# A change to a kernel

A Trainium2 kernel in raw Bass. Each change is traced through the code before it is run; then its result is given, and at the end why.

## The inputs

From the reference program:

~~~python
D_MODEL = 1024
BATCH = 1
SEQ = 512
DEPTH = 2
DEC_BATCH = 1
DEC_SEQ = 32
PAST_LEN = 128
CHUNK = 64
N_EVEN = (DEPTH + 1) // 2
N_ODD = DEPTH // 2
EPS = 1e-6
NEG_INF = -1e30
A_WIDTH = D_MODEL // 2
A_CONV = 3
B_HEADS = 8
B_KV_HEADS = 2
B_HEAD_DIM = 64
IDX_HEADS = 8
IDX_DIM = 32
TOPK_MAX = 256
Q_BLOCK = 128
REL_BUCKETS = 32
REL_MAX_DIST = 128
RNN_WIDTH = D_MODEL
RNN_BLOCKS = 8
RNN_BLOCK = RNN_WIDTH // RNN_BLOCKS
C_CONV = 4
RG_C = 8.0
MEM_LEN = 256
X_HEADS = 4
X_HEAD_DIM = D_MODEL // X_HEADS
D_FF = 2816
F_CONV = 3
EVEN_SIZES = (A_WIDTH, A_WIDTH, A_WIDTH, B_HEADS * B_HEAD_DIM, B_KV_HEADS * B_HEAD_DIM,
              B_KV_HEADS * B_HEAD_DIM, IDX_HEADS * IDX_DIM, IDX_DIM, IDX_HEADS)
EVEN_IN = 3 * A_WIDTH + B_HEADS * B_HEAD_DIM + 2 * B_KV_HEADS * B_HEAD_DIM + IDX_HEADS * IDX_DIM + IDX_DIM + IDX_HEADS
EVEN_OUT = A_WIDTH + B_HEADS * B_HEAD_DIM
kernel_name = "hybrid_streaming_conv_dsa_rglru_step"
~~~

The reference program's inputs, by name, type and shape:

~~~text
x_prompt: float32 [1, 512, 1024]
x_sample: float32 [1, 32, 1024]
cache_b_k: float32 [1, 1, 128, 2, 64]
cache_b_v: float32 [1, 1, 128, 2, 64]
cache_b_kidx: float32 [1, 1, 128, 32]
state_a_conv: float32 [1, 1, 2, 512]
state_c_conv: float32 [1, 1, 3, 1024]
state_c_h: float32 [1, 1, 1024]
state_ffn_conv: float32 [2, 1, 2, 2816]
cache_mem_k: float32 [2, 1, 256, 4, 256]
cache_mem_v: float32 [2, 1, 256, 4, 256]
mem_prompt: float32 [1, 256, 1024]
rel_table: float32 [32, 8]
g_mix: float32 [2, 1024]
w_in_even: float32 [1, 1024, 2600]
a_conv_w: float32 [1, 3, 512]
b_q_norm: float32 [1, 64]
b_k_norm: float32 [1, 64]
w_out_even: float32 [1, 1024, 1024]
w_in_odd: float32 [1, 1024, 2048]
c_conv_w: float32 [1, 4, 1024]
c_conv_b: float32 [1, 1024]
c_w_a: float32 [1, 8, 128, 128]
c_b_a: float32 [1, 1024]
c_w_i: float32 [1, 8, 128, 128]
c_b_i: float32 [1, 1024]
c_lambda: float32 [1, 1024]
w_out_odd: float32 [1, 1024, 1024]
g_mem: float32 [2, 1024]
g_x: float32 [2, 1024]
w_xq: float32 [2, 1024, 1024]
w_xk: float32 [2, 1024, 1024]
w_xv: float32 [2, 1024, 1024]
x_q_norm: float32 [2, 256]
x_k_norm: float32 [2, 256]
w_xo: float32 [2, 1024, 1024]
g_ffn: float32 [2, 1024]
w_up: float32 [2, 1024, 5632]
f_conv_w: float32 [2, 3, 2816]
f_conv_b: float32 [2, 2816]
w_down: float32 [2, 2816, 1024]
~~~

## The kernel

This version passes the check below. Parts that the changes do not touch are left out, as marked.

~~~python
import math
from contextlib import ExitStack
import numpy as np
import concourse.bass as bass
from concourse import mybir
P = 128
PROMPT, GAP, SAMPLE = 512, 4, 32
SS = PROMPT + GAP
T = SS + SAMPLE
H = T // 2
D, KT = 1024, 8
PAST = 128
DEPTH = 2
HEADS, HD, IDX_HEADS, IDX_DIM = 8, 64, 8, 32
XHEADS, MEM = 4, 256
FF_T, HALF_T = 22, 11
KEYS = PROMPT + PAST + SAMPLE
EPS = 1e-6
NEG = -1e30
TAKEN = -3e38
CHUNK_MAX = HALF_T * P
F32 = mybir.dt.float32
F32R = mybir.dt.float32r
BF16 = mybir.dt.bfloat16
# ... lines 25 to 33 stand in the diff
    PAR[_name] = (_at, _n)
    _at += _n
PAR_COLS = _at
A_TILES = 4
EVEN_HEAD = 9
ODD = [("key", 0), ("conv", 0), ("conv", 1), ("conv", 2), ("key", 1), ("conv", 3), ("key", 2), ("conv", 4), ("key", 3),
       ("conv", 5), ("key", 4), ("conv", 6), ("key", 5), ("conv", 7), ("key", 6), ("gate", 0), ("key", 7)] + [
# ... lines 41 to 44 left out
PHASES = [("in_even", EVEN_HEAD + 5 * A_TILES, 1024), ("mv0", 8, 1024), ("out_even", 8, 1024),
          ("xq0", 8, 1024), ("xo0", 8, 1024),
          ("up0a", 22, 1024), ("down0a", 8, CHUNK_MAX), ("up0b", 22, 1024), ("down0b", 8, CHUNK_MAX),
          ("odd", 24, None), ("mv1", 8, 1024), ("out_odd", 8, 1024),
          ("xq1", 8, 1024), ("xo1", 8, 1024),
          ("up1a", 22, 1024), ("down1a", 8, CHUNK_MAX), ("up1b", 22, 1024), ("down1b", 8, CHUNK_MAX)]
C0, T0, COLS = {}, {}, []
_c = _t = 0
for _name, _n, _cols in PHASES:
    C0[_name], T0[_name] = _c, _t
    COLS += ODD_COLS if _cols is None else [_cols] * _n
    _c += _n
    _t += {"mv0": 2, "mv1": 2}.get(_name, _n)
N_CHUNKS, N_EVICTS = _c, _t
# ... lines 59 to 65 stand in the diff
TOPK_TILES = [1, 2, 3, 4]
SC_OFF = {1: 0, 2: 256, 3: 640, 4: 1152}
MB_OFF = {0: 0, 1: 128, 2: 384, 3: 768, 4: 1280}
BIAS_OFF = {0: 384, 1: 256, 2: 128, 3: 0, 4: 256}
IDX_GROUPS = [(j, half) for j in TOPK_TILES for half in range(2)]
TOPK_ROUNDS = [(j, r) for j in TOPK_TILES for r in range(QTILES[j][4])]
UNITS = [(j, n, t) for j in range(5) for t in range(4) for n in range(2)]
PAIRS = len(UNITS) // 2
STD_USES = [("n", 0), ("m", 0)] + [("h", u) for u in range(9)] + [("n", 1)] + [("h", u) for u in range(9, 13)] + [
    ("n", 2), ("n", 3), ("k", 0), ("k", 1), ("n", 4)] + [("h", u) for u in range(13, 17)] + [("n", 5)]
# ... lines 76 to 81 stand in the diff
class Steps:
    def __init__(self):
        self.base, self.local = 0, 0
    def next(self):
        self.local += 1
        return self.base + self.local
    def enter(self, i, per_turn):
# ... lines 89 to 93 left out
def build(nc, a, o, scratch, bands):
    ctx = ExitStack()
    with ctx:
# ... lines 97 to 103 left out
        def pack(start, limit, items):
            out = []
            for name, shape, dt in items:
                out.append(at(name, shape, dt, start))
                start += size(shape, dt)
            assert start <= limit, (items[0][0], start, limit)
            return out
        tile_b = size([P, T], F32)
        X_AT = 16512
        XHL_AT = X_AT + KT * T * 4
        HHL_AT = XHL_AT + 2 * KT * T * 4
        HALF_B = size([P, HALF_T, T], F32)
        W_AT = HHL_AT + 2 * HALF_B
        C_AT = W_AT + 6 * CHUNK_MAX * 4
        END = 229344
        X = at("X", [P, KT, T], F32, X_AT)
        XH, XL = pack(XHL_AT, HHL_AT, [("XH", [P, KT, T], F32R), ("XL", [P, KT, T], F32R)])
        HH, HL = pack(HHL_AT, W_AT, [("HH", [P, HALF_T, T], F32R), ("HL", [P, HALF_T, T], F32R)])
        HTAIL, LTAIL = HHL_AT + KT * T * 4, HHL_AT + HALF_B + KT * T * 4
        WRAW = pack(W_AT, C_AT, [("WRAW0", [P, CHUNK_MAX], F32), ("WRAW1", [P, CHUNK_MAX], F32)])
        WHI = pack(W_AT + 2 * CHUNK_MAX * 4, C_AT, [("WHI0", [P, CHUNK_MAX], F32R), ("WHI1", [P, CHUNK_MAX], F32R)])
        WLO = pack(W_AT + 4 * CHUNK_MAX * 4, C_AT, [("WLO0", [P, CHUNK_MAX], F32R), ("WLO1", [P, CHUNK_MAX], F32R)])
        consts = [("RSTD", [P, T], F32), ("PR", [P, PAR_COLS], F32), ("CST", [P, 512], F32), ("CSTB", [P, 256], BF16),
# ... lines 127 to 135 stand in the diff
                                           ("CV", [P, 2, D], F32)])
        MRAW = at("MRAW", [P, 8, MEM], F32, M_AT)
        SQ, SQA, STD = pack(S_AT, END, [("SQ", [P, 2, T], F32), ("SQA", [P, T], F32), ("STD", [P, T], F32)])
        S2 = S_AT + size([P, 2, T], F32) + 2 * tile_b
        IQ, KI, WQ = pack(M_AT + 8192, M_AT + 2 * 8192, [("IQ", [P, 2, T], F32), ("KI", [P, KEYS], F32), ("WQ", [P, 5, 8], F32)])
        QT, KTT, VF, VT, SC, MB, M8 = pack(S2, END, [
            ("QT", [P, 4, T], F32), ("KTT", [P, KEYS], F32), ("VF", [P, T], F32), ("VT", [P, 6, P], F32),
            ("SC", [P, 1312], F32), ("MB", [P, 1440], BF16), ("M8", [P, 8], F32)])
        EB = at("EB", [P, 8, 512], F32, M_AT + 2 * 8192)
        BT, OH, RT, MSQ = pack(M_AT + 2 * 8192, S_AT, [("BT", [8, 640], F32), ("OH", [32, 640], F32),
                                                       ("RT", [32, 8], F32), ("MSQ", [P, 8, MEM], F32)])
# ... lines 147 to 150 left out
        KWB = at("KWB", [P, T], F32, HTAIL + 2208)
        PTS = at("PTS", [P, 2, 2, 4, 4, P], F32, XHL_AT)
        MH = [at("MH0", [P, 8, MEM], F32R, HHL_AT + A_TILES * T * 4), at("MH1", [P, 8, MEM], F32R, M_AT + 2 * 8192)]
# ... lines 154 to 164 left out
        XHf, HHf, MHf = XH[:].bitcast(F32), HH[:].bitcast(F32), [m[:].bitcast(F32) for m in MH]
        WHIf = [w[:].bitcast(F32) for w in WHI]
        PS = nc.alloc_psum_tensor("PS", [P, 2, 2, 512], F32)
        AX = nc.alloc_psum_tensor("AX", [P, 4, 512], F32)
        PSB = PS[:].rearrange("p s h n -> p (s h) n")
        def score_bank(s, h):
            return PS[:, s % 2, h, :] if s else AX[:, 2 + h, :]
        def sem(name):
            return ctx.enter_context(nc.semaphore(name))
        raw_landed = [sem("raw_landed0"), sem("raw_landed1")]
        hi_done, lo_done, chunk_done, evicted = sem("hi_done"), sem("lo_done"), sem("chunk_done"), sem("evicted")
        par_landed, cst_landed, bias_in_landed = sem("par_landed"), sem("cst_landed"), sem("bias_in_landed")
        x_landed = [sem(f"x_landed{i}") for i in range(KT // 2)]
        mem_landed, kv_landed, cache_landed, out_stored = sem("mem_landed"), sem("kv_landed"), sem("cache_landed"), sem("out_stored")
# ... lines 179 to 184 stand in the diff
        rmt_done, rmc_ready, mh_ready, ml_ready = sem("rmt_done"), sem("rmc_ready"), sem("mh_ready"), sem("ml_ready")
        band_mm, band_vec, ki_ready, wt_done, wq_ready = sem("band_mm"), sem("band_vec"), sem("ki_ready"), sem("wt_done"), sem("wq_ready")
        vt_mm, vt_ready, idx_mm, relu_done, idx_sum = sem("vt_mm"), sem("vt_ready"), sem("idx_mm"), sem("relu_done"), sem("idx_sum")
        r2_ready, yc_tap = sem("r2_ready"), sem("yc_tap")
        mb_ready, yc_ready, yh_even, yl_even = sem("mb_ready"), sem("yc_ready"), sem("yh_even"), sem("yl_even")
        qk_done, lg_ready, exp_done, p_ready = sem("qk_done"), sem("lg_ready"), sem("exp_done"), sem("p_ready")
        pt_done, pt_read, pv_done = sem("pt_done"), sem("pt_read"), sem("pv_done")
        xs_done, xnm, xexp, xp, xt_done = sem("xs_done"), sem("xnm"), sem("xexp"), sem("xp"), sem("xt_done")
        xt_read, xpv_done, xyh, xyl = sem("xt_read"), sem("xpv_done"), sem("xyh"), sem("xyl")
        gb_ready, gconv0, gconv, gelu_done = sem("gb_ready"), sem("gconv0"), sem("gconv"), sem("gelu_done")
        hh_ready, hl_ready = sem("hh_ready"), sem("hl_ready")
        lam_a, lam_v, rconv0, rx_ready = sem("lam_a"), sem("lam_v"), sem("rconv0"), sem("rx_ready")
        rxh, rxl, gates_read = sem("rxh"), sem("rxl"), sem("gates_read")
        ig_used, decay_ready, root_ready, scanned, last_kept = sem("ig_used"), sem("decay_ready"), sem("root_ready"), sem("scanned"), sem("last_kept")
        gelu2, ry, ryh, ryl = sem("gelu2"), sem("ry"), sem("ryh"), sem("ryl")
        k1_sq, k1_sum, k1_mm, k1_std, k1_out = sem("k1_sq"), sem("k1_sum"), sem("k1_mm"), sem("k1_std"), sem("k1_out")
        def par(name, i=0, n=1):
            if isinstance(i, int):
                return PR[:, PAR[name][0] + i:PAR[name][0] + i + n]
            return PR[:, bass.ds(i + PAR[name][0], n)]
        def logits(u):
            return LG[u % 6 // 3][:, u % 3, :]
        def halves(ap):
            return ap.rearrange("p (h n) -> p h n", h=2)
# ... lines 209 to 213 left out
        def _(sp):
            def load(c, src, cols, parity):
                if not isinstance(c, int) or c >= 2:
                    sp.wait_ge(lo_done, c * 2 - 2)
                sp.dma_start(WRAW[parity][:, 0:cols], src).then_inc(raw_landed[parity], 16)
            def stream(ph, first=0, last=None):
                c0 = C0[ph] + first
                with sp.Fori(0, ((LEN[ph] if last is None else last) - first) // 2) as i:
                    for k in range(2):
                        load(i * 2 + (c0 + k), a["w_" + ph][i * 2 + (first + k)], COLS[c0 + k], (c0 + k) % 2)
# ... lines 224 to 241 stand in the diff
            sp.dma_start(VT[:, 4, :], a["cache_v"]).then_inc(kv_landed, 16)
            stream("in_even", 3, EVEN_HEAD)
            sp.wait_ge(band_vec, 2)
            sp.dma_start(scratch, BT[:]).then_inc(band_out, 16)
            sp.wait_ge(band_out, 16)
            rows = bass.AP(tensor=scratch.tensor, offset=P - 1, ap=[[640, HEADS], [-1, P], [1, 512]])
            sp.dma_start(bands, rows).then_inc(band_out, 16)
            stream("in_even", EVEN_HEAD, EVEN_HEAD + 4)
            sp.wait_ge(band_out, 32)
            sp.dma_start(EB[:], bands.rearrange("h p x -> p h x")).then_inc(band_in, 16)
            n = 0
            stream("in_even", EVEN_HEAD + 4)
            sp.wait_ge(hn_out, HN0["in_even"] + 5)
# ... lines 255 to 259 left out
            sp.wait_ge(out_stored, 16 * n)
            stream("mv0")
            sp.wait_ge(yc_ready, A_TILES)
            n += store(o["a_state"], AST[:])
            stream("out_even")
            for l in range(DEPTH):
# ... lines 266 to 274 left out
                sp.wait_ge(*((yl_even, A_TILES + 5) if l == 0 else (chunk_done, C0["out_odd"])))
                sp.dma_start(CK[:], a["cache_mk"][l]).then_inc(cache_landed, 16)
                sp.dma_start(CV[:], a["cache_mv"][l]).then_inc(cache_landed, 16)
                sp.wait_ge(*((hn_out, HN0["mk0"] + 4) if l == 0 else (k1_out, 2)))
                n += store(o["mem_k"][l], MK[:])
                sp.wait_ge(evicted, T0[f"mv{l}"] + 2)
                n += store(o["mem_v"][l], MV[:])
                stream(f"xo{l}")
                if l == 0:
                    sp.wait_ge(out_stored, 16 * n)
                    sp.wait_ge(xs_done, 5)
                    sp.wait_ge(xpv_done, 5)
                    sp.dma_start(MRAW[:], a["mem"]).then_inc(mem_landed, 16)
# ... lines 288 to 290 left out
                sp.wait_ge(gb_ready, FF_T * (l + 1))
                n += store(o["f_state"][l], FST[:])
                sp.wait_ge(out_stored, 16 * n)
            for m in range(KT):
                sp.wait_ge(evicted, T0["down1b"] + m + 1)
                n += store(o["y"][:, m, :], X[:, m, :])
            sp.wait_ge(out_stored, 16 * n)
        @block.gpsimd
        def _(pool):
            def lo(c, cols, parity, halved=False):
                cuts = parts(None, cols, halved)
                for n, first, last in cuts:
                    pool.wait_ge(hi_done, c * 2 + n)
                    pool.tensor_tensor(WLO[parity][:, first:last], WRAW[parity][:, first:last], WHIf[parity][:, first:last],
                                       ALU.subtract).then_inc(lo_done, 2 // len(cuts))
# ... lines 306 to 312 stand in the diff
                    unused_columns(A_TILES, KT)
                halved = c in IN_HALVES
                stop = min(x for x in (C0["out_even"], C0["odd"], C0["mv1"], N_CHUNKS) if x > c)
                pair, n = COLS[c:c + 2], 0
                while c + 2 * n + 2 <= stop and COLS[c + 2 * n:c + 2 * n + 2] == pair and all(
                        (c + 2 * n + k in IN_HALVES) == halved for k in range(2)):
                    n += 1
                if n == 0:
                    lo(c, COLS[c], c % 2, halved)
# ... lines 322 to 329 left out
        def _(act):
            def hi(c, parity, cols, turn):
                act.wait_ge(raw_landed[parity], turn * 16 + 16)
                if not isinstance(c, int) or c >= 2:
                    act.wait_ge(chunk_done, c - 1)
                cuts = parts(c if isinstance(c, int) else None, cols)
                for _, first, last in cuts:
                    act.activation(WHI[parity][:, first:last], WRAW[parity][:, first:last],
                                   ACT.Copy).then_inc(hi_done, 2 // len(cuts))
            def ahead(c):
                if c + 2 < N_CHUNKS:
                    hi(c + 2, c % 2, COLS[c + 2], (c + 2) // 2)
            def norm_tile(norm, m, k):
                g, g0 = GAIN[norm]
                if not isinstance(m, int) or 8 * norm + m >= 2:
                    act.wait_ge(sq_summed, m + (8 * norm - 1))
                act.activation(XH[:, m, :], X[:, m, :], ACT.Copy, scale=par(g, m + g0)).then_inc(xh_ready, 1)
                act.activation(SQ[:, k, :], X[:, m, :], ACT.Square).then_inc(sq_ready, 1)
# ... lines 348 to 351 left out
            def std(norm):
                act.wait_ge(ssq_done, norm + 1)
                std_free(("n", norm))
                act.activation(halves(STD[:]), AX[:, 0:2, 0:H], ACT.Sqrt, bias=par("eps")).then_inc(std_ready, 1)
            def head_square(u, src, ready):
                act.wait_ge(evicted, ready)
                if u:
                    act.wait_ge(hn_mm, u)
                dst = SQ[:, 0, :] if u < 5 else SQ[:, :, 0:MEM] if src.shape[-1] == MEM else SQ[:]
                act.activation(dst, src, ACT.Square).then_inc(hn_sq, 1)
            def head_std(u, memory):
# ... lines 363 to 365 left out
                act.activation(out, src, ACT.Sqrt, bias=par("eps")).then_inc(hn_std, 1)
            def residual(ph):
                norm, c0, t0 = FEEDS.get(ph), C0[ph], T0[ph]
                def tile(m, k):
                    if norm is not None:
                        act.wait_ge(evicted, m + (t0 + 1))
                        norm_tile(norm, m, k)
                with act.Fori(0, LEN[ph] // 2 - 1) as i:
                    for k in range(2):
                        c = c0 + 2 + k
                        hi(i * 2 + c, c % 2, COLS[c], i + c // 2)
                        tile(i * 2 + k, k)
                for m in (LEN[ph] - 2, LEN[ph] - 1):
                    ahead(c0 + m)
                    tile(m, m % 2)
            def memory_high(l, m):
                if m == 0:
                    act.wait_ge(mem_landed, 16 * (l + 1))
# ... lines 384 to 406 stand in the diff
            act.wait_ge(evicted, t0 + 3)
            act.activation(KI[0:96, 0:PROMPT], KWB[0:96, 0:PROMPT], ACT.Copy)
            act.activation(KI[0:96, PROMPT + PAST:KEYS], KWB[0:96, SS:T], ACT.Copy)
            act.activation(KI[96:128, 0:PROMPT], KWB[0:32, 0:PROMPT], ACT.Copy)
            act.activation(KI[96:128, PROMPT + PAST:KEYS], KWB[0:32, SS:T], ACT.Copy).then_inc(ki_ready, 1)
            ahead(c0 + 3)
# ... lines 413 to 426 left out
            def conv_high(t):
                act.wait_ge(yc_ready, t + 1)
                act.activation(HH[:, t, :], YC[:], ACT.Copy).then_inc(yh_even, 1)
            def conv_tap(t):
                act.wait_ge(evicted, t0 + EVEN_HEAD + 5 * t + 3)
                act.activation(YC[:], UB[:, 4:552], ACT.Copy, scale=par("a_w", 3 * t + 2)).then_inc(yc_tap, 1)
                act.wait_ge(yc_tap, 2 * t + 1)
                act.activation(UB[:, SS + 2:SS + 4], par("a_hist", 4 * t, 2), ACT.Copy).then_inc(yc_tap, 1)
            act.wait_ge(std_read, 1)
            act.activation(R2[:], RSTD[:], ACT.Square).then_inc(r2_ready, 1)
# ... lines 437 to 464 left out
            def evict_pt(u):
# ... lines 466 to 471 left out
                if j < 4:
                    src = AX[:, u % 2, 0:kb * P].rearrange("p (k q) -> p k q", q=P)
                    act.activation(PTS[:, j % 2, n, 0:kb, t, :], src, ACT.Copy).then_inc(pt_read, 1)
                else:
                    act.activation(PTS[:, j % 2, n, 0, t, 0:nq], AX[:, u % 2, 0:nq], ACT.Copy)
                    act.activation(PTS[0:32, j % 2, n, 1, t, 0:nq], AX[0:32, u % 2, P:P + nq], ACT.Copy).then_inc(pt_read, 1)
            def evict_o(j):
# ... lines 479 to 481 left out
                act.activation(HH[:, 4:8, q0:q0 + nq], src, ACT.Copy).then_inc(yh_even, 1)
            for p in range(PAIRS + 4):
                if p < PAIRS:
                    for u in (2 * p, 2 * p + 1):
# ... lines 486 to 488 left out
                        act.activation(logits(u)[0:nq, 0:nk], logits(u)[0:nq, 0:nk], ACT.Exp, scale=-1.0,
                                       bias=STAT[0:nq, 0, u:u + 1], accum_out=STAT[0:nq, 1, u:u + 1]).then_inc(exp_done, 1)
# ... lines 491 to 496 left out
            def cross(l):
# ... lines 498 to 501 left out
                def exponentials(s):
# ... lines 503 to 506 left out
                    for i in range(4):
                        act.activation(px[0:nq, i, :], score_bank(s, i // 2)[0:nq, 256 * (i % 2):256 * (i % 2) + 256],
                                       ACT.Exp, scale=1.0 / 16, bias=STAT[0:nq, 2, 4 * s + i:4 * s + i + 1],
                                       accum_out=STAT[0:nq, 3, 4 * s + i:4 * s + i + 1]).then_inc(xexp, 1)
# ... lines 511 to 518 left out
                for s in range(1, 7):
                    if s < 5:
                        exponentials(s)
                    if s < 6:
# ... lines 523 to 526 left out
                        if XUNITS[v] < 4:
                            act.activation(PTX[:, v % 2, :, :], AX[:, 0:2, :], ACT.Copy).then_inc(xt_read, 1)
# ... lines 529 to 540 left out
            def ffn_up(l, half):
# ... lines 542 to 544 left out
                def tile(f, between):
                    act.wait_ge(gb_ready, f + (q0 + 1))
                    act.activation(YB[:], GB[:, 4:552], ACT.Identity, scale=par("f_w", f * 3 + (3 * q0 + 2)),
                                   bias=par("f_b", f + q0)).then_inc(gconv0, 1)
# ... lines 549 to 551 left out
                    act.wait_ge(evicted, f * 2 + (t0 + 2))
                    act.activation(HH[:, f, :], H32[:], ACT.Copy).then_inc(hh_ready, 1)
# ... lines 554 to 562 left out
            def softplus():
                act.activation(SP[:], par("lam", 0, 8), ACT.Abs).then_inc(lam_a, 1)
                act.wait_ge(lam_a, 1)
                act.activation(SP[:], SP[:], ACT.Exp, scale=-1.0).then_inc(lam_a, 1)
            def odd_layer():
                c0, t0 = C0["odd"], T0["odd"]
                def first_tap(m):
                    act.wait_ge(evicted, t0 + ODD.index(("conv", m)) + 1)
                    act.activation(RB[:, m, :], RCV[:, 4:552], ACT.Identity, scale=par("c_w", 4 * m + 3),
                                   bias=par("c_b", m)).then_inc(rconv0, 1)
                    act.wait_ge(rconv0, 2 * m + 1)
                    act.activation(RCV[:, SS + 1:SS + 4], par("c_hist", 4 * m, 3), ACT.Copy).then_inc(rconv0, 1)
                def conv_high(m):
                    act.wait_ge(rx_ready, m + 1)
                    act.activation(HH[:, m, :], RB[:, m, :], ACT.Copy).then_inc(rxh, 1)
                def gate_tanh(m):
                    act.wait_ge(chunk_done, c0 + [GATES_BEHIND.get(item) for item in ODD].index(m) + 1)
                    act.activation(halves(RA[m]), AX[:, 0:2, 0:H], ACT.Tanh, scale=0.5,
                                   bias=HB[:, m:m + 1]).then_inc(gates_read, 1)
                    if m:
                        act.wait_ge(ig_used, m)
                    act.activation(halves(RIG), AX[:, 2:4, 0:H], ACT.Tanh, scale=0.5,
                                   bias=HB[:, 8 + m:9 + m]).then_inc(gates_read, 1)
                def decay(m):
                    act.wait_ge(gates_read, 2 * m + 2)
                    act.activation(RU[:, m, :], RA[m], ACT.Tanh, scale=SP[:, m:m + 1], bias=SP[:, m:m + 1]).then_inc(decay_ready, 1)
                    act.wait_ge(decay_ready, 2 * m + 1)
                    act.activation(RA[m], RA[m], ACT.Exp, scale=NSP[:, m:m + 1], bias=NSP[:, m:m + 1]).then_inc(decay_ready, 1)
                def roots(q):
                    act.wait_ge(decay_ready, 8 * q + 8)
                    act.activation(RU[:, 4 * q:4 * q + 4, :], RU[:, 4 * q:4 * q + 4, :], ACT.Sqrt, scale=0.25).then_inc(root_ready, 1)
                def key_square(hd):
                    act.wait_ge(evicted, MKT[1][2 * hd + 1] + 1)
                    if hd:
                        act.wait_ge(k1_sum, hd)
                    act.activation(SQ[:, :, 0:MEM], MK[:, 2 * hd:2 * hd + 2, :], ACT.Square).then_inc(k1_sq, 1)
                def key_std(p):
                    act.wait_ge(k1_mm, p + 1)
                    std_free(("k", p))
                    act.activation(STD[:, 0:512], odd_key_mean(p), ACT.Sqrt, bias=par("eps")).then_inc(k1_std, 1)
                def gelu(m):
                    act.wait_ge(evicted, t0 + ODD.index(("gate", m)) + 1)
                    act.activation(RG[:, m, :], RG[:, m, :], ACT.Gelu_apprx_tanh).then_inc(gelu2, 1)
                    act.wait_ge(scanned, m + 1)
                    act.activation(HST[:, m, :], RB[:, m, PROMPT - 1:T:T - PROMPT], ACT.Copy).then_inc(last_kept, 1)
                def out_high(m):
                    act.wait_ge(ry, m + 1)
                    act.activation(HH[:, m, :], RB[:, m, :], ACT.Copy).then_inc(ryh, 1)
# ... lines 611 to 664 left out
        def _(pe):
            def product(out, wh, wl, xh, xl, start, stop):
                for w, xs, first, last in ((wh, xh, start, False), (wh, xl, False, False), (wl, xh, False, stop)):
                    for dst, x in zip(out, xs):
                        ins = pe.matmul(dst, w, x, start=first, stop=last)
                return ins
# ... lines 671 to 680 stand in the diff
                    if ready is not None:
# ... lines 682 to 688 stand in the diff
                    ins = behind()
                ins.then_inc(chunk_done, 1)
            def linear(ph, kt, rh, rl, ready, base, behind_first=None, first=0):
                c0, t0, n = C0[ph], T0[ph], LEN[ph]
                for m in (0, 1):
                    chunk(c0 + m, (c0 + m) % 2, t0 + m, (t0 + m) % 2, kt, rh, rl, ready if m == 0 else None, base)
                    if m == 0 and behind_first:
                        behind_first()
                with pe.Fori(1, n // 2) as i:
                    for k in range(2):
                        chunk(i * 2 + (c0 + k), (c0 + k) % 2, i * 2 + (t0 + k), (t0 + k) % 2, kt, rh, rl)
            def mean_square(norm):
                pe.wait_ge(sq_summed, 8 * norm + 8)
                if HN_BEFORE[norm]:
                    pe.wait_ge(hn_std, HN_BEFORE[norm])
                for i in range(2):
                    ins = pe.matmul(AX[:, i, 0:H], ONES_D, SQA[:, i * H:(i + 1) * H], start=True, stop=True)
                ins.then_inc(ssq_done, 1)
            def head_mean(u):
                if u < 5:
                    pe.wait_ge(hn_sq, u + 1)
                    cuts, src, ones = [(0, H), (H, T)], SQ[:, 0, :], ONES_B
                else:
                    pe.wait_ge(hn_sum, u - 4)
                    cuts = [(0, MEM)] if 5 <= u < 9 else [(0, H), (H, T)]
                    src, ones = SQA[:], ONES_X
                if u:
                    pe.wait_ge(hn_std, u)
                if u < 5:
                    pe.wait_ge(relu_done, u + 1)
                for i, (lo_, hi_) in enumerate(cuts):
                    ins = pe.matmul(AX[:, i, 0:hi_ - lo_], ones, src[:, lo_:hi_], start=True, stop=True)
# ... lines 721 to 727 stand in the diff
                q0, nq, k0, nk, _ = QTILES[j]
# ... lines 729 to 734 stand in the diff
                    pe.wait_ge(hn_std, s)
                pe.wait_ge(relu_done, s)
                for i in range(4):
# ... lines 738 to 757 stand in the diff
                even_chunk(4 + u, lambda: index_group(u))
                if u == 0:
                    pe.wait_ge(relu_done, 1)
                    for i, (q0, nq) in enumerate([(0, P), (P, P), (2 * P, P), (3 * P, P), (SS, SAMPLE)]):
                        ins = pe.transpose(AX[0:nq, 3, 8 * i:8 * i + 8], KWB[96:104, q0:q0 + nq], IDENT[96:104, 96:104])
                    ins.then_inc(wt_done, 1)
                head_mean(u)
            def key_chunk(l, m, halfway=None):
                c, t = MKC[l][m], MKT[l][m]
                chunk(c, c % 2, t, t % 2, KT, MH[l], ML[l], ml_ready if m == 0 else None, 8 * l, halfway=halfway)
            def values_up():
# ... lines 769 to 771 left out
                pe.transpose(AX[0:32, 2, 0:P], VF[:, SS:T], IDENT).then_inc(vt_mm, 1)
# ... lines 773 to 783 left out
            def memory_values(l):
                for ch in range(2):
                    t = T0[f"mv{l}"] + ch
                    pe.wait_ge(evicted, t - 1)
                    for q in range(4):
# ... lines 789 to 798 left out
                        ins.then_inc(chunk_done, 1)
# ... lines 800 to 804 left out
            pe.wait_ge(evicted, T0["mv0"] + 2)
# ... lines 806 to 853 left out
            def cross(l):
# ... lines 855 to 857 left out
                def scores(s):
# ... lines 859 to 861 left out
                    if s == 1:
                        pe.wait_ge(evicted, t0 + 8)
# ... lines 864 to 933 left out
            def odd_layer():
# ... lines 935 to 944 left out
                def key_mean(p):
# ... lines 946 to 948 left out
                    pe.matmul(odd_key_mean(p), ONES_X, SQA[:, 0:512], start=True, stop=True).then_inc(k1_mm, 1)
                for i, (kind, m) in enumerate(ODD):
# ... lines 951 to 955 left out
                    else:
                        chunk(c, c % 2, t, t % 2, KT, XH, XL, xl_ready if i == 1 else None, 8 * norm,
                              halfway=(lambda: mean_square(norm)) if i == 1 else None,
# ... lines 959 to 977 left out
        def _(dve):
# ... lines 979 to 982 left out
            def norm_tile(norm, m, k):
                g, g0 = GAIN[norm]
                dve.wait_ge(xh_ready, m + (8 * norm + 1))
                dve.scalar_tensor_tensor(XL[:, m, :], X[:, m, :], par(g, m + g0), XHf[:, m, :], ALU.mult,
                                         ALU.subtract).then_inc(xl_ready, 1)
                dve.wait_ge(sq_ready, m + (8 * norm + 1))
                if not isinstance(m, int) or 8 * norm + m:
                    dve.wait_ge(sq_summed, m + 8 * norm)
                dve.tensor_tensor(SQA[:], SQA[:], SQ[:, k, :], ALU.add).then_inc(sq_summed, 1)
            def zero_sum(norm):
                if norm:
                    dve.wait_ge(ssq_done, norm)
                    dve.wait_ge(hn_out, HN_BEFORE[norm])
                link(dve.memset(SQA[:], 0.0))
            def rstd(norm):
                dve.wait_ge(std_ready, norm + 1)
                dve.reciprocal(RSTD[:], STD[:]).then_inc(std_read, 1)
                dve.wait_ge(std_read, STD_USES.index(("n", norm)) + 1)
            def evict(c, t, slot, dst, wait=True):
                dve.wait_ge(chunk_done, c + 1)
                dve.tensor_tensor(halves(dst), PS[:, slot, :, 0:H], halves(RSTD[:]), ALU.mult).then_inc(evicted, 1)
            def head_sum(u, cols):
                dve.wait_ge(hn_sq, u + 1)
                dve.wait_ge(hn_out, u)
                dve.tensor_tensor(SQA[:, 0:cols], SQ[:, 0, 0:cols], SQ[:, 1, 0:cols], ALU.add).then_inc(hn_sum, 1)
            def head_rstd(u, cols):
                dve.wait_ge(hn_std, u + 1)
                if 0 < u < 5:
                    dve.wait_ge(hn_out, u)
                dve.reciprocal(SQA[:, 0:cols], STD[:, 0:cols]).then_inc(std_read, 1)
                dve.wait_ge(std_read, STD_USES.index(("h", u)) + 1)
            def memory_low(l, m):
# ... lines 1015 to 1029 stand in the diff
            dve.tensor_tensor(MSQ[:, 0, :], MSQ[:, 0, :], MSQ[:, 1, :], ALU.add).then_inc(msum_ready, 1)
            c0, t0 = C0["in_even"], T0["in_even"]
            def even(i, dst):
# ... lines 1033 to 1047 stand in the diff
            dve.tensor_copy(BT[:, 512:640], AX[0:8, 2, 0:128]).then_inc(band_vec, 1)
            for m in range(4, 8):
                memory_low(0, m)
            rounds = list(TOPK_ROUNDS)
            def topk(n):
                for _ in range(min(n, len(rounds))):
                    j, r = rounds.pop(0)
# ... lines 1055 to 1061 left out
            def index_sum(s):
# ... lines 1063 to 1066 left out
                for i in range(4):
# ... lines 1068 to 1070 left out
                    else:
                        dve.scalar_tensor_tensor(out, RL[0:nq, i, 0:nk], w, out, ALU.mult, ALU.add).then_inc(idx_sum, 1)
# ... lines 1073 to 1075 left out
            for u in range(5):
                even(4 + u, QT[:, u + 1, :] if u < 3 else (YC[:], VF[:])[u - 3])
                if u == 0:
                    dve.wait_ge(wt_done, 1)
                    scale = float(IDX_HEADS * IDX_DIM) ** -0.5
                    dve.tensor_scalar(WQ[:, 0:4, :], AX[:, 3, 0:32].rearrange("p (j h) -> p j h", j=4), scale, None, ALU.mult)
                    dve.tensor_scalar(WQ[0:32, 4, :], AX[0:32, 3, 32:40], scale, None, ALU.mult).then_inc(wq_ready, 1)
# ... lines 1083 to 1085 left out
                if u < 4:
                    dve.scalar_tensor_tensor(QT[:, u, :], QT[:, u, :], GQ[:, 0:1], SQA[:], ALU.mult, ALU.mult).then_inc(hn_out, 1)
# ... lines 1088 to 1093 left out
            def key_tile(l, m):
                dve.wait_ge(chunk_done, MKC[l][m] + 1)
                dve.tensor_tensor(MK[:, m, :], PS[:, MKT[l][m] % 2, 0, 0:MEM], RM[:], ALU.mult).then_inc(evicted, 1)
# ... lines 1097 to 1099 left out
                    ins = dve.scalar_tensor_tensor(MK[:, 2 * hd + d, :], MK[:, 2 * hd + d, :], par("xk", 2 * l + d),
                                                   SQA[:, 0:MEM], ALU.mult, ALU.mult)
                ins.then_inc(hn_out, 1)
            def memory_values(l, ch):
                dve.wait_ge(chunk_done, C0[f"mv{l}"] + 4 * ch + 4)
# ... lines 1105 to 1107 left out
                ins.then_inc(evicted, 1)
            def last_columns(ap):
                return ap.rearrange("p (s n) -> p s n", s=2)[:, :, 34:36]
            def conv_low(t):
                dve.wait_ge(yh_even, t + 1)
                dve.tensor_tensor(HL[:, t, :], YC[:], HHf[:, t, :], ALU.subtract).then_inc(yl_even, 1)
                dve.wait_ge(yl_even, t + 1)
            for t in range(A_TILES):
# ... lines 1116 to 1118 left out
                dve.wait_ge(chunk_done, c0 + i + 1)
                dve.tensor_tensor(halves(CB[:]), PS[:, (t0 + i) % 2, :, 0:H], halves(R2[:]), ALU.mult).then_inc(evicted, 1)
# ... lines 1121 to 1130 left out
                dve.wait_ge(chunk_done, c0 + i + 3)
                dve.wait_ge(evicted, t0 + i + 2)
                slot = (t0 + i + 2) % 2
                dve.tensor_tensor(AST[:, t, :].rearrange("p (s n) -> p s n", s=2), last_columns(PS[:, slot, 1, H - 72:H]),
                                  last_columns(CB[:, T - 72:T]), ALU.mult)
                dve.tensor_tensor(halves(UB[:, 4:552]), PS[:, slot, :, 0:H], halves(CB[:]), ALU.mult).then_inc(evicted, 1)
# ... lines 1137 to 1146 left out
                dve.wait_ge(evicted, t0 + i + 5)
# ... lines 1148 to 1211 left out
                        ins = dve.scalar_tensor_tensor(QX[:, 2 * hd + d, :], QX[:, 2 * hd + d, :], par("xq", 2 * l + d),
                                                       SQA[:], ALU.mult, ALU.mult)
# ... lines 1214 to 1274 left out
                    dve.tensor_copy(GB[:, SS + 2:SS + 4], par("f_hist", f * 4 + 4 * q0, 2)).then_inc(gb_ready, 1)
                    dve.wait_ge(gconv0, f + (q0 + 1))
                    link(dve.scalar_tensor_tensor(YB[:], GB[:, 3:551], par("f_w", f * 3 + (3 * q0 + 1)), YB[:], ALU.mult, ALU.add))
                    dve.scalar_tensor_tensor(YB[:], GB[:, 2:550], par("f_w", f * 3 + 3 * q0), YB[:], ALU.mult,
                                             ALU.add).then_inc(gconv, 1)
# ... lines 1280 to 1359 left out
                        ins = dve.scalar_tensor_tensor(MK[:, 4 * p + i, :], MK[:, 4 * p + i, :], par("xk", 2 + i % 2),
                                                       SQA[:, MEM * (i // 2):MEM * (i // 2) + MEM], ALU.mult, ALU.mult)
# ... lines 1362 to 1452 left out
def kernel(**inputs):
# ... lines 1454 to 1482 left out
        "f_w": cat([taps(w) for w in f["f_conv_w"]], 1), "f_b": cat([cols(b) for b in f["f_conv_b"]], 1),
# ... lines 1484 to 1509 left out
    odd = _chunks(f["w_in_odd"][0], KT)
# ... lines 1511 to 1521 left out
    ins = {k: nc.dram_tensor(f"in_{k}", v.shape, mybir.dt.from_np(v.dtype), kind="ExternalInput").ap()
           for k, v in arrays.items()}
# ... lines 1524 to 1546 left out
~~~

## The check

Each version is built for the chip and then run in the instruction-level simulator with its race detector on. The run must end, and the outputs must be finite and agree with the reference within bounds. A version can fail by a data race, a semaphore race, a deadlock, NaN or inf, wrong values, a read of memory that it has not written, or a refusal by the build. The simulator fills memory that was never written with NaN and refuses most reads of bytes that still belong to an earlier tile.

## Change 1, to the kernel above

~~~diff
--- before.py
+++ after.py
@@ -25,9 +25,9 @@
 ALU = mybir.AluOpType
 ACT = mybir.ActivationFunctionType
 AXX = mybir.AxisListType.X
-PAR_FIELDS = [("g_mix", 16), ("g_x", 16), ("g_ffn", 16), ("g_mem", 16), ("xq", 4), ("xk", 4), ("bq", 1),
+PAR_FIELDS = [("eps", 1), ("g_mix", 16), ("g_x", 16), ("g_ffn", 16), ("g_mem", 16), ("xq", 4), ("xk", 4), ("bq", 1),
               ("bk", 1), ("a_w", 12), ("c_w", 32), ("c_b", 8), ("ba", 8), ("bi", 8), ("lam", 8),
-              ("f_w", 132), ("f_b", 44), ("a_hist", 16), ("c_hist", 32), ("f_hist", 176), ("h0", 8), ("eps", 1)]
+              ("f_w", 132), ("f_b", 44), ("a_hist", 16), ("c_hist", 32), ("f_hist", 176), ("h0", 8)]
 PAR = {}
 _at = 0
 for _name, _n in PAR_FIELDS:
@@ -59,7 +59,7 @@
 MK_AT = [[("in_even", EVEN_HEAD + 5 * (_m // 2) + 1 + 2 * (_m % 2)) for _m in range(8)], [("odd", ODD.index(("key", _m))) for _m in range(8)]]
 MKC = [[C0[_p] + _i for _p, _i in _row] for _row in MK_AT]
 MKT = [[T0[_p] + _i for _p, _i in _row] for _row in MK_AT]
-IN_HALVES = {*range(C0["in_even"] + EVEN_HEAD, C0["mv0"] + 8), *range(C0["odd"], C0["out_odd"] + 2)}
+IN_HALVES = {C0["in_even"], C0["in_even"] + 1, *range(C0["in_even"] + EVEN_HEAD, C0["mv0"] + 8), *range(C0["odd"], C0["out_odd"] + 2)}
 def parts(c, cols, halved=False):
     return [(1, 0, 512), (2, 512, cols)] if halved or c in IN_HALVES else [(2, 0, cols)]
 QTILES = [(128 * j, 128, 0, 128 * (j + 1), 0 if j == 0 else 16) for j in range(4)] + [(SS, SAMPLE, PROMPT, PAST + SAMPLE, 5)]
@@ -76,6 +76,9 @@
 HN0 = {"in_even": 0, "mk0": 5, "xq0": 9, "xq1": 13}
 READS = {"in_even": 0, "xq0": 1, "up0a": 2, "odd": 3, "xq1": 4, "up1a": 5}
 FEEDS = {"out_even": 1, "xo0": 2, "down0b": 3, "out_odd": 4, "xo1": 5}
+THIRD_SLOT = 2
+POOL_TILES = (6, 7)
+PAR_FIRST = PAR["bq"][0]
 XUNITS = [0, 1, 2, 4, 3]
 HN_BEFORE = [0, 9, 13, 13, 13, 17]
 GAIN = [("g_mix", 0), ("g_x", 0), ("g_ffn", 0), ("g_mix", 8), ("g_x", 8), ("g_ffn", 8)]
@@ -127,9 +130,9 @@
                   ("RM", [P, MEM], F32), ("RMC", [P, 2], F32), ("SP", [P, 8], F32), ("NSP", [P, 8], F32),
                   ("SPT", [P, 4, 8], F32), ("HB", [P, 16], F32), ("GQ", [P, 1], F32),
                   ("FST", [P, FF_T, 4], F32), ("AST", [P, 4, 4], F32), ("CSTATE", [P, 8, 6], F32),
-                  ("HST", [P, 8, 2], F32), ("STAT", [P, 4, 40], F32)]
+                  ("HST", [P, 8, 2], F32), ("STAT", [P, 4, 40], F32), ("WARM", [P, 1], F32)]
         M_AT = C_AT + sum(size(s, d) for _, s, d in consts)
-        RSTD, PR, CST, CSTB, RM, RMC, SP, NSP, SPT, HB, GQ, FST, AST, CSTATE, HST, STAT = pack(C_AT, M_AT, consts)
+        RSTD, PR, CST, CSTB, RM, RMC, SP, NSP, SPT, HB, GQ, FST, AST, CSTATE, HST, STAT, WARM = pack(C_AT, M_AT, consts)
         IDENT, ONES_D, ONES_X, ONES_B = (CST[:, 128 * i:128 * i + 128] for i in range(4))
         S_AT = M_AT + 4 * 8192
         MK, MV, CK, CV = pack(M_AT, S_AT, [("MK", [P, 8, MEM], F32), ("MV", [P, 2, D], F32), ("CK", [P, 8, MEM], F32),
@@ -179,6 +182,7 @@
         band_out, band_in = sem("band_out"), sem("band_in")
         v_step, pool_init = sem("v_step"), sem("pool_init")
         xh_ready, xl_ready, sq_ready, sq_summed = sem("xh_ready"), sem("xl_ready"), sem("sq_ready"), sem("sq_summed")
+        xl_pool, warm_in, warm_out = sem("xl_pool"), sem("warm_in"), sem("warm_out")
         ssq_done, std_ready, std_read = sem("ssq_done"), sem("std_ready"), sem("std_read")
         hn_sq, hn_sum, hn_mm, hn_std, hn_out = sem("hn_sq"), sem("hn_sum"), sem("hn_mm"), sem("hn_std"), sem("hn_out")
         msq_ready, msum_ready, mssq_mm, mstd_ready = sem("msq_ready"), sem("msum_ready"), sem("mssq_mm"), sem("mstd_ready")
@@ -224,18 +228,18 @@
             def store(dst, src):
                 sp.dma_start(dst, src).then_inc(out_stored, 16)
                 return 1
-            sp.dma_start(PR[:], a["par"]).then_inc(par_landed, 16)
+            sp.dma_start(PR[:, 0:PAR_FIRST], a["par"][:, 0:PAR_FIRST]).then_inc(par_landed, 16)
+            load(0, a["w_in_even"][0], COLS[0], 0)
             for m in range(0, KT, 2):
                 sp.dma_start(X[:, m:m + 2, :], a["x"][:, m:m + 2, :]).then_inc(x_landed[m // 2], 16)
-                if m == 0:
-                    load(0, a["w_in_even"][0], COLS[0], 0)
+            load(1, a["w_in_even"][1], COLS[1], 1)
+            sp.dma_start(PR[:, PAR_FIRST:PAR_COLS], a["par"][:, PAR_FIRST:PAR_COLS]).then_inc(par_landed, 16)
             sp.dma_start(CST[:], a["cst"]).then_inc(cst_landed, 16)
-            load(1, a["w_in_even"][1], COLS[1], 1)
             sp.dma_start(CSTB[:], a["cstb"]).then_inc(cst_landed, 16)
+            load(2, a["w_in_even"][2], COLS[2], 0)
             sp.dma_start(MRAW[:], a["mem"]).then_inc(mem_landed, 16)
             sp.dma_start(OH[:], a["onehot"]).then_inc(bias_in_landed, 16)
             sp.dma_start(RT[:], a["rel"]).then_inc(bias_in_landed, 16)
-            load(2, a["w_in_even"][2], COLS[2], 0)
             sp.dma_start(KTT[:, PROMPT:PROMPT + PAST], a["cache_k"]).then_inc(kv_landed, 16)
             for g in range(4):
                 sp.dma_start(KI[32 * g:32 * g + 32, PROMPT:PROMPT + PAST], a["cache_ki"]).then_inc(kv_landed, 16)
@@ -306,7 +310,14 @@
             def unused_columns(first, last):
                 pool.memset(HHf[:, first:last, PROMPT:SS], 0.0).then_inc(pool_init, 1)
                 pool.memset(HL[:].bitcast(F32)[:, first:last, PROMPT:SS], 0.0).then_inc(pool_init, 1)
-            c = 0
+            lo(0, COLS[0], 0, True)
+            pool.wait_ge(par_landed, 16)
+            for m in POOL_TILES:
+                pool.wait_ge(xh_ready, m + 1)
+                pool.scalar_tensor_tensor(XL[:, m, :], X[:, m, :], par("g_mix", m), XHf[:, m, :], ALU.mult,
+                                          ALU.subtract).then_inc(xl_pool, 1)
+            lo(1, COLS[1], 1, True)
+            c = 2
             while c < N_CHUNKS:
                 if c == C0["out_even"]:
                     pool.wait_ge(chunk_done, c)
@@ -384,23 +395,29 @@
                 act.activation(MH[l][:, m, :], MRAW[:, m, :], ACT.Copy, scale=par("g_mem", 8 * l + m)).then_inc(mh_ready, 1)
             def key_square(hd):
                 head_square(HN0["mk0"] + hd, MK[:, 2 * hd:2 * hd + 2, :], MKT[0][2 * hd + 1] + 1)
+            c0, t0 = C0["in_even"], T0["in_even"]
             act.wait_ge(par_landed, 16)
+            act.activation(WARM[:], par("eps"), ACT.Sqrt)
+            hi(0, 0, COLS[0], 0)
             for m in range(KT):
                 if m % 2 == 0:
                     act.wait_ge(x_landed[m // 2], 16)
-                norm_tile(0, m, m % 2)
-                if m == 1:
-                    hi(0, 0, COLS[0], 0)
+                act.activation(XH[:, m, :], X[:, m, :], ACT.Copy, scale=par("g_mix", m)).then_inc(xh_ready, 1)
             hi(1, 1, COLS[1], 0)
+            for m in range(KT):
+                if m >= 2:
+                    act.wait_ge(sq_summed, m - 1)
+                act.activation(SQ[:, m % 2, :], X[:, m, :], ACT.Square).then_inc(sq_ready, 1)
+                if m == 2:
+                    ahead(c0)
+            act.wait_ge(par_landed, 32)
             act.wait_ge(mem_landed, 16)
             act.activation(MSQ[:], MRAW[:], ACT.Square).then_inc(msq_ready, 1)
-            c0, t0 = C0["in_even"], T0["in_even"]
-            ahead(c0)
             std(0)
             ahead(c0 + 1)
             act.wait_ge(mssq_mm, 1)
             std_free(("m", 0))
-            act.activation(STD[:, 0:MEM], AX[:, 2, 0:MEM], ACT.Sqrt, bias=par("eps")).then_inc(mstd_ready, 1)
+            act.activation(STD[:, 0:MEM], AX[:, 0, 0:MEM], ACT.Sqrt, bias=par("eps")).then_inc(mstd_ready, 1)
             for m in range(4):
                 memory_high(0, m)
             ahead(c0 + 2)
@@ -671,10 +688,13 @@
             def chunk(c, parity, t, slot, kt, rh, rl, ready=None, base=0, skip=0, halfway=None, behind=None):
                 halved = isinstance(c, int) and c in IN_HALVES
                 pe.wait_ge(lo_done, c * 2 + (1 if halved else 2))
-                if not isinstance(t, int) or t >= 2:
+                if not isinstance(t, int) or t >= 3:
                     pe.wait_ge(evicted, t - 1)
                 for k in range(kt):
-                    if halfway is not None and k == kt // 2:
+                    if isinstance(halfway, dict):
+                        if k in halfway:
+                            halfway[k]()
+                    elif halfway is not None and k == kt // 2:
                         halfway()
                     if halved and k == kt // 2:
                         pe.wait_ge(lo_done, c * 2 + 2)
@@ -682,7 +702,8 @@
                         pe.wait_ge(ready, base[k] if isinstance(base, list) else base + k + 1)
                     w = slice(skip + P * k, skip + P * k + P)
                     cut = [slice(0, H), slice(H, T)] if rh.shape[-1] == T else [slice(0, MEM)]
-                    ins = product([PS[:, slot, i, 0:c_.stop - c_.start] for i, c_ in enumerate(cut)],
+                    dst = AX[:, 2:4, :] if isinstance(t, int) and t == THIRD_SLOT else PS[:, slot, :, :]
+                    ins = product([dst[:, i, 0:c_.stop - c_.start] for i, c_ in enumerate(cut)],
                                   WHI[parity][:, w], WLO[parity][:, w], [rh[:, k, c_] for c_ in cut],
                                   [rl[:, k, c_] for c_ in cut], k == 0, k == kt - 1)
                 if behind is not None:
@@ -721,7 +742,8 @@
                 ins.then_inc(hn_mm, 1)
             c0, t0 = C0["in_even"], T0["in_even"]
             def even_chunk(i, halfway=None):
-                chunk(c0 + i, (c0 + i) % 2, t0 + i, (t0 + i) % 2, KT, XH, XL, xl_ready if i == 0 else None, 0,
+                chunk(c0 + i, (c0 + i) % 2, t0 + i, (t0 + i) % 2, KT, XH, XL, xl_ready if i == 0 else None,
+                      [min(k + 1, POOL_TILES[0]) for k in range(KT)],
                       halfway=halfway)
             def index_group(s):
                 j, half = IDX_GROUPS[s]
@@ -729,6 +751,7 @@
                 if s == 0:
                     pe.wait_ge(ki_ready, 1)
                     pe.wait_ge(kv_landed, 96)
+                    pe.wait_ge(rmc_ready, 1)
                     pe.wait_ge(band_vec, 2)
                 elif s < 6:
                     pe.wait_ge(wq_ready, 1)
@@ -738,20 +761,24 @@
                     g = slice(32 * i, 32 * i + 32)
                     ins = pe.matmul(AX[0:nq, i, 0:nk], IQ[g, half, q0:q0 + nq], KI[g, k0:k0 + nk], start=True, stop=True)
                 ins.then_inc(idx_mm, 1)
-            even_chunk(0)
+            pe.wait_ge(warm_in, 1)
+            for i in range(4):
+                ins = pe.matmul(AX[:, 0, :], SQA[:, 0:P], SQA[:, 0:512], start=True, stop=True)
+            ins.then_inc(warm_out, 1)
+            even_chunk(0, {m: (lambda n=n: pe.wait_ge(xl_pool, n + 1)) for n, m in enumerate(POOL_TILES)})
+            even_chunk(1)
             pe.wait_ge(cst_landed, 32)
-            mean_square(0)
+            even_chunk(2, {1: lambda: mean_square(0)})
             pe.wait_ge(msum_ready, 1)
-            pe.matmul(AX[:, 2, 0:MEM], ONES_D, MSQ[:, 0, :], start=True, stop=True).then_inc(mssq_mm, 1)
-            even_chunk(1)
-            even_chunk(2)
+            pe.wait_ge(std_ready, 1)
+            pe.matmul(AX[:, 0, 0:MEM], ONES_D, MSQ[:, 0, :], start=True, stop=True).then_inc(mssq_mm, 1)
+            even_chunk(3)
             pe.wait_ge(std_read, 2)
             for i in range(2):
-                ins = pe.transpose(AX[:, 3, P * i:P * i + P], RM[:, P * i:P * i + P], IDENT)
+                ins = pe.transpose(AX[:, 1, P * i:P * i + P], RM[:, P * i:P * i + P], IDENT)
             ins.then_inc(rmt_done, 1)
-            even_chunk(3)
             pe.wait_ge(bias_in_landed, 32)
-            pe.wait_ge(rmc_ready, 1)
+            pe.wait_ge(evicted, 3)
             pe.matmul(AX[0:8, 3, :], RT[:], OH[:, 0:512], start=True, stop=True)
             pe.matmul(AX[0:8, 2, 0:128], RT[:], OH[:, 512:640], start=True, stop=True).then_inc(band_mm, 1)
             for u in range(5):
@@ -1015,15 +1042,22 @@
                 dve.wait_ge(mh_ready, 8 * l + m + 1)
                 dve.scalar_tensor_tensor(ML[l][:, m, :], MRAW[:, m, :], par("g_mem", 8 * l + m), MHf[l][:, m, :], ALU.mult,
                                          ALU.subtract).then_inc(ml_ready, 1)
-            zero_sum(0)
+            dve.memset(SQA[:], 0.0).then_inc(warm_in, 1)
             dve.memset(UB[:, 0:4], 0.0)
             dve.wait_ge(par_landed, 16)
+            for m in range(POOL_TILES[0]):
+                dve.wait_ge(xh_ready, m + 1)
+                dve.scalar_tensor_tensor(XL[:, m, :], X[:, m, :], par("g_mix", m), XHf[:, m, :], ALU.mult,
+                                         ALU.subtract).then_inc(xl_ready, 1 if m + 1 < POOL_TILES[0] else KT - m)
+            dve.wait_ge(warm_out, 1)
+            for m in range(KT):
+                dve.wait_ge(sq_ready, m + 1)
+                if m:
+                    dve.wait_ge(sq_summed, m)
+                dve.tensor_tensor(SQA[:], SQA[:], SQ[:, m % 2, :], ALU.add).then_inc(sq_summed, 1)
+            dve.wait_ge(par_landed, 32)
             dve.tensor_scalar(HB[:], par("ba", 0, 16), 0.5, None, ALU.mult)
             dve.tensor_scalar(GQ[:], par("bq"), float(HD) ** -0.5, None, ALU.mult)
-            for m in range(KT):
-                if m % 2 == 0:
-                    dve.wait_ge(x_landed[m // 2], 16)
-                norm_tile(0, m, m % 2)
             dve.wait_ge(msq_ready, 1)
             link(dve.tensor_tensor(MSQ[:, 0:4, :], MSQ[:, 0:4, :], MSQ[:, 4:8, :], ALU.add))
             link(dve.tensor_tensor(MSQ[:, 0:2, :], MSQ[:, 0:2, :], MSQ[:, 2:4, :], ALU.add))
@@ -1033,15 +1067,16 @@
                 evict(c0 + i, t0 + i, (t0 + i) % 2, dst)
             rstd(0)
             even(0, IQ[:, 0, :])
+            even(1, IQ[:, 1, :])
+            dve.wait_ge(chunk_done, c0 + 3)
+            dve.tensor_tensor(halves(KWB[:]), AX[:, 2:4, 0:H], halves(RSTD[:]), ALU.mult).then_inc(evicted, 1)
             dve.wait_ge(mstd_ready, 1)
             dve.reciprocal(RM[:], STD[:, 0:MEM]).then_inc(std_read, 1)
-            even(1, IQ[:, 1, :])
-            even(2, KWB[:])
             for m in range(4):
                 memory_low(0, m)
             dve.wait_ge(rmt_done, 1)
-            dve.tensor_copy(RMC[:, 0:1], AX[:, 3, 0:1])
-            dve.tensor_copy(RMC[:, 1:2], AX[:, 3, P:P + 1]).then_inc(rmc_ready, 1)
+            dve.tensor_copy(RMC[:, 0:1], AX[:, 1, 0:1])
+            dve.tensor_copy(RMC[:, 1:2], AX[:, 1, P:P + 1]).then_inc(rmc_ready, 1)
             even(3, QT[:, 0, :])
             dve.wait_ge(band_mm, 1)
             dve.tensor_copy(BT[:, 0:512], AX[0:8, 3, :]).then_inc(band_vec, 1)
~~~

### Trace

1. Hunks in the diff's order.
 - `PAR_FIELDS`: `eps` moves to column 0.
 - `IN_HALVES` gains chunks 0 and 1. New constants are `THIRD_SLOT = 2`, `POOL_TILES = (6, 7)` and `PAR_FIRST`.
 - A tile `WARM` [P,1] and semaphores `xl_pool`, `warm_in`, `warm_out` are added.
 - SP: PR arrives in two DMAs, both incrementing `par_landed`, and the loads are reordered.
 - Pool: `lo(0)`, XL tiles 6 and 7, `lo(1)`, then the loop from 2.
 - Act: a warm Sqrt, `hi(0)`, all XH, `hi(1)`, squares with `ahead(c0)` inside, then `par_landed` 32. The memory mean moves to AX bank 0.
 - PE: tile 2 goes to AX banks 2-3, the evicted wait starts at t=3, there are warm matmuls, and RM transposes go to bank 1.
 - DVE: XL 0-5, then sums, then HB/GQ. KWB is evicted from AX and RMC read from bank 1.

2. Columns: 1 + 16*4 + 4 + 4 = 73, so `PAR_FIRST` is 73 and columns 0-72 hold eps, gains, xq and xk. `par("ba", 0, 16)` still has `bi` right behind `ba`. The total stays 559. The host's packing of `par` is left out.

3. Space, since END is near. Unpadded, C_AT = 16512 + 17536 + 35072 + 48224 + 33792 = 151136. Unpadded, the constants with WARM sum to 9596, so M_AT = 160732 and S_AT = 193500. Unpadded, S2 = 193500 + 4384 + 4384 = 202268. The unpadded QT..M8 pack is 8768+2688+2192+3072+5248+2880+32 = 24880 and ends at 227148, below 229344. Any padding inside `size` is not printed; without it 2196 bytes remain behind this pack.

4. Can `par_landed` be met by the wrong increments? SP issues `sp.dma_start(PR[:, 0:PAR_FIRST], ...).then_inc(par_landed, 16)`, then load(0), four X loads and load(1), then `sp.dma_start(PR[:, PAR_FIRST:PAR_COLS], ...).then_inc(par_landed, 16)`. `load` waits only for `c >= 2`, so nothing on SP waits between the two par DMAs. Act, Pool and DVE each execute `wait_ge(par_landed, 16)`. The full sum is 32, so 16 is an intermediate value. The Trainium skill's DMA page states that completion is not FIFO per issuing engine, and that two DMAs in flight on one semaphore can let the earlier count pass before the earlier data has landed. With 8 engine increments from each DMA the wait passes while part of columns 0-72 is missing.

5. Does another wait order the second DMA behind the first's landing? Act's first use, `act.activation(WARM[:], par("eps"), ...)`, has only the 16 wait. No wait on an X or raw semaphore stands before Act's wait at 16 or between SP's two par DMAs, and issue order on SP does not order completion. Elsewhere the printed code keeps this apart: `x_landed` is four semaphores, `cst_landed` is awaited at 32, `band_out` has a wait of 16 between its DMAs, and `raw_landed[0]` gets its second load only after `lo_done` 2. The old code had one PR DMA. The suspicion stands: the wait at 16 can be met by different increments.

6. Pool and PE start. `lo(0)` waits hi_done 1 and 2, given by the halved `hi(0)`. Tiles 6 and 7 wait xh_ready 7 and 8. DVE increments xl_ready 1 for m=0..4 and 3 for m=5, reaching 8. PE waits 1,2,...,6,6,6, with xl_pool 1 and 2 at k=6 and 7. Chunk 0 therefore has all its XL. The half waits are lo_done 1 and 2, then 3 and 4 for chunk 1. From c=2 Pool finds three pairs and then a single chunk 8, because 9 is halved.

7. Is there a cycle through `load(2)`? It waits lo_done 2, which needs `hi(0)` and the first par and raw loads, all issued earlier. Act's hi(2) waits raw_landed0 32 and chunk_done 1. Chunk 0 needs XH (done), XL from DVE and Pool, and warm_in; none waits on the squares. Then mean_square in chunk 2 waits sq_summed 8; Act proceeds through the squares to m=7, and its wait `sq_summed, m - 1` is met by DVE after warm_out. MRAW is issued after load(2), so Act reaches std(0). No cycle appears.

8. SQA and SQ: memset increments warm_in, PE reads SQA four times and increments warm_out, and DVE waits it before summing. That closes both the removed `link` and the write after read. SQ[m%2] is rewritten only after tile m-2 was summed.

9. AX banks. Tile 2 takes 2-3, while the warm matmuls and mean_square take 0-1. The memory mean overwrites bank 0 after `pe.wait_ge(std_ready, 1)`. The bank 1 transposes follow std_read 2. The band matmuls on 3 and 2 follow `evicted, 3`, which is the KWB read. RMC's read of bank 1 is protected by the moved `pe.wait_ge(rmc_ready, 1)` before the first index group. DVE's order rmc, even(3), band needs only chunk_done 4 and band_mm, both ahead of chunk 4.

10. PS slots: t=3 waits evicted 2, so tile 1 has left slot 1. t=4 waits 3, so tile 0 has left slot 0. Counts for `evicted` keep the order 0, 1, 2, 3, and Act's KI copies still wait at 3, after KWB.

11. HB and GQ now follow `par_landed` 32, the complete sum, so those reads are sound. Their consumers come far later. Pool's `scalar_tensor_tensor` has all operands in SBUF, so the PSUM ban is not touched. Whether the build takes that opcode on Pool is not stated by the Trainium skill; the same engine already writes F32R in `lo`.

12. Weighing: the slots, banks and handshakes close. What remains is `par_landed`, where three engines wait for 16 while two unordered DMAs of 16 are outstanding. It lies at the first instructions of Act and exists on every schedule as an unordered increment, even if values often come out right. The forecast is that the race detector should report a semaphore race; the doubt is whether it treats two DMAs of one issuing queue as ordered.

Verdict before the run: it fails with a semaphore race (chance of passing: 13 in 100).

### Result

The version was refused by the build.

~~~text
ValueError: I-931: Engine Pool is invalid for TensorScalarPtr instruction. Must be DVE. A scalar_tensor_tensor runs only on the Vector engine (DVE), and the compiler refuses the program. Use nc.vector.scalar_tensor_tensor
  line 1565, in kernel: build(nc, ins, outs, scratch, bands)
  line 302, in build: @block.gpsimd
  line 317, in _: pool.scalar_tensor_tensor(XL[:, m, :], X[:, m, :], par("g_mix", m), XHf[:, m, :], ALU.mult,
~~~

## Trying a fix

The message refuses `pool.scalar_tensor_tensor` (line 317, inside the Pool block of line 302): it is a TensorScalarPtr instruction, which only DVE may run. The change's loop over `POOL_TILES` brought it in; step 11 left that question open, and no other printed Pool line uses it. The repair must form `X * g_mix - XH` for tiles 6 and 7 with Pool still subtracting. `tensor_tensor` is already accepted in `lo`, so Act supplies the product in `QT[:, 2:4, :]`, which the printed code first writes at tiles 5 and 6, long after chunk 0 consumed XL. Moving both tiles to DVE would undo the split. The refusal also hid the `par_landed` race of steps 4 and 5: SP must see 16 before issuing the second PR DMA.

~~~diff
--- before.py
+++ after.py
@@ -234,4 +234,5 @@
                 sp.dma_start(X[:, m:m + 2, :], a["x"][:, m:m + 2, :]).then_inc(x_landed[m // 2], 16)
             load(1, a["w_in_even"][1], COLS[1], 1)
+            sp.wait_ge(par_landed, 16)
             sp.dma_start(PR[:, PAR_FIRST:PAR_COLS], a["par"][:, PAR_FIRST:PAR_COLS]).then_inc(par_landed, 16)
             sp.dma_start(CST[:], a["cst"]).then_inc(cst_landed, 16)
@@ -312,9 +313,7 @@
                 pool.memset(HL[:].bitcast(F32)[:, first:last, PROMPT:SS], 0.0).then_inc(pool_init, 1)
             lo(0, COLS[0], 0, True)
-            pool.wait_ge(par_landed, 16)
             for m in POOL_TILES:
                 pool.wait_ge(xh_ready, m + 1)
-                pool.scalar_tensor_tensor(XL[:, m, :], X[:, m, :], par("g_mix", m), XHf[:, m, :], ALU.mult,
-                                          ALU.subtract).then_inc(xl_pool, 1)
+                pool.tensor_tensor(XL[:, m, :], QT[:, m - 4, :], XHf[:, m, :], ALU.subtract).then_inc(xl_pool, 1)
             lo(1, COLS[1], 1, True)
             c = 2
@@ -403,4 +402,6 @@
                 if m % 2 == 0:
                     act.wait_ge(x_landed[m // 2], 16)
+                if m in POOL_TILES:
+                    act.activation(QT[:, m - 4, :], X[:, m, :], ACT.Copy, scale=par("g_mix", m))
                 act.activation(XH[:, m, :], X[:, m, :], ACT.Copy, scale=par("g_mix", m)).then_inc(xh_ready, 1)
             hi(1, 1, COLS[1], 0)
~~~

Pool now runs only an opcode it already runs. Act writes each product before the XH copy whose `xh_ready` Pool awaits, and `xl_pool` through chunk 0 orders Pool's read before DVE refills QT. The second PR DMA's increments follow the 16 counted by the other waits, and the first DMA waits for nothing, so no cycle appears. No count or space total moves. The risks are an unprinted tile over QT early on, and further faults the refusal hid. Chance of passing: 77 in 100.

The patched version passed the check.

The pass confirms that the build takes Pool's `tensor_tensor` here; the patched version was not run on a chip. The patch cures the refusal and keeps Pool's subtraction, but moves two multiplies to Act. The `par_landed` hunk was not tested alone, and it holds back SP's later DMAs. "SP must see 16" is too strong: a separate semaphore for the second DMA would also order those waits.

## Why change 1 failed

By the build's message, a `scalar_tensor_tensor` runs only on DVE, whatever its waits, operands or shape. Before the change, each printed `scalar_tensor_tensor` was issued by `dve`, and Pool's printed compute was `tensor_tensor` and `memset`, which the build accepted. The build stops at the refusal, so no wait or semaphore of the failing version was exercised.

On a chip. The build refuses this version, so no program exists and nothing reaches a chip.

The trace in hindsight. Step 11 reached the deciding call and let it go with a precedent: "the same engine already writes F32R in `lo`." That precedent fits only the output dtype. `lo` issues `pool.tensor_tensor`, a different instruction without a pointer scalar, so this was the first printed use of the opcode on Pool. Step 12 then left the open question out of its ranking, though a refusal by the build comes before any race. Its "What remains is `par_landed`" is therefore false, and the verdict names a failure that the run did not reach.

Steps 4 and 5 are sound as reasoning: the second DMA's increments are ordered neither after the waits at 16 nor after the increments that those waits count. The failing version never ran, so no run shows this race. The patched version places `sp.wait_ge(par_landed, 16)` between the two DMAs, which orders the second one's increments after the counted ones.

Step 11's remark that the reads after 32 are sound holds. The recounts of 73 and 559 agree, as do the `xl_ready` total of 8 and the three pairs plus chunk 8. Step 9's "needs only `chunk_done` 4 and `band_mm`" leaves out DVE's wait on `rmt_done` before the RMC copies; PE issues those transposes ahead of chunk 4 too, so the step's conclusion stands.

To carry over. When a change moves an operation to another engine, check that this exact instruction, here `scalar_tensor_tensor`, is accepted there, and do not take a `tensor_tensor` on that engine as proof. If this stays open, weigh it before any race, because the build judges it first.
